# A change to a kernel

A Trainium2 kernel in raw Bass. Each change is traced through the code before it is run; then its result is given, and at the end why.

## The inputs

From the reference program:

~~~python
D_MODEL = 1024
BATCH = 1
SEQ = 512
DEPTH = 1
N_Q_HEADS = 8
N_KV_HEADS = 2
Q_PER_KV = N_Q_HEADS // N_KV_HEADS
HEAD_DIM = D_MODEL // 16
WINDOW = 128
BLOCK = 128
BRANCH_WIDTH = D_MODEL // 2
KV_WIDTH = N_KV_HEADS * HEAD_DIM
LRU_BLOCKS = 8
LRU_BLOCK_DIM = BRANCH_WIDTH // LRU_BLOCKS
CONV_WIDTH = 4
CONV_PAD = (2, 1)
LRU_C = 8.0
SSM_GROUP = 16
SSM_GROUPS = BRANCH_WIDTH // SSM_GROUP
SSM_STATE = 64
N_BRANCH = 3
IN_COLS = BRANCH_WIDTH + 2 * KV_WIDTH + 3 * BRANCH_WIDTH + N_BRANCH * D_MODEL
N_GROUPS = 4
EXPERTS_PER_GROUP = 4
TOP_K = 2
D_EXPERT = D_MODEL // 4
NORM_EPS = 1e-6
MASK_VALUE = -1e30
kernel_name = 'hybrid_gated_swa_rglru_s5_hmoe'
~~~

The reference program's inputs, by name, type and shape:

~~~text
x: float32 [1, 512, 1024]
norm1_g: float32 [1, 1024]
w_in: float32 [1, 1024, 5376]
attn_sink: float32 [1, 8]
lru_conv_w: float32 [1, 4, 512]
lru_conv_b: float32 [1, 512]
lru_w_r: float32 [1, 2, 8, 64, 64]
lru_b_r: float32 [1, 2, 512]
lru_w_i: float32 [1, 2, 8, 64, 64]
lru_b_i: float32 [1, 2, 512]
lru_lambda: float32 [1, 2, 512]
ssm_a_re: float32 [1, 2, 32, 64]
ssm_a_im: float32 [1, 2, 32, 64]
ssm_log_step: float32 [1, 2, 32]
ssm_b_re: float32 [1, 2, 32, 64, 16]
ssm_b_im: float32 [1, 2, 32, 64, 16]
ssm_c_re: float32 [1, 32, 16, 64]
ssm_c_im: float32 [1, 32, 16, 64]
ssm_d: float32 [1, 512]
ssm_w_glu: float32 [1, 512, 1024]
ssm_b_glu: float32 [1, 1024]
w_branch: float32 [1, 3, 512, 1024]
w_out: float32 [1, 1024, 1024]
norm2_g: float32 [1, 1024]
moe_w_group: float32 [1, 1024, 4]
moe_b_group: float32 [1, 4]
moe_w_expert: float32 [1, 1024, 16]
moe_b_expert: float32 [1, 16]
moe_w1: float32 [1, 4, 4, 1024, 256]
moe_w3: float32 [1, 4, 4, 1024, 256]
moe_w2: float32 [1, 4, 4, 256, 1024]
final_norm_g: float32 [1024]
~~~

## The kernel

This version passes the check below. Parts that the changes do not touch are left out, as marked.

~~~python
import numpy as np
import concourse.bass as bass
from concourse import mybir
from contextlib import ExitStack
T, D = 512, 1024
P = 128
NT, KT = T // P, D // P
NQ, NKV, HD = 8, 2, 64
GQ = NQ // NKV
BW = D // 2
CT = BW // P
NBR = 3
COL_K, COL_V = BW, BW + NKV * HD
COL_XR = BW + 2 * NKV * HD
COL_GR, COL_U = COL_XR + BW, COL_XR + 2 * BW
COL_GATE = COL_XR + 3 * BW
CONV = 4
LB = 64
LRU_C = 8.0
G, C, N = 32, 16, 64
L = 8
NC = T // L
GP = G // 2
E, FE, NGRP = 16, 256, 4
SLAB = 2048
ROUND = E * P
MAXR = T // P
KC = 4
KC_K = KT // KC
EPS = 1e-6
NEG = -1e30
SCALE = HD ** -0.5
K_ID, K_DIST, K_TRI, K_ONE, K_E128, K_REV, K_DLT, K_END = 0, 128, 512, 640, 768, 784, 800, 816
R_G1, R_CW, R_CB, R_BR, R_BI, R_LAM, R_BG, R_END = 0, 8, 24, 28, 36, 44, 52, 60
def constants():
    c = np.zeros((P, K_END), np.float32)
    p = np.arange(P)
# ... lines 38 to 49 left out
    def __init__(self, size):
        self.size, self.jobs = size, []
    def add(self, key, by):
        self.jobs.append((key, by))
    def index(self, key):
        return next(n for n, (k, _) in enumerate(self.jobs) if k == key)
    def emptied(self, n):
        by = self.jobs[n][1]
        return by, sum(1 for _, b in self.jobs[:n + 1] if b == by)
def key_blocks(nb):
    lo, hi = max(0, nb - 1), min(NT - 1, nb + 1)
    return lo, hi - lo + 1
SSM_STEPS = {
# ... lines 63 to 67 left out
C_POWERS = {(0, 0): 0, (0, 2): 1, (0, 6): 2, (2, 1): 3}
def gates_order():
    order = [("u", n) for n in range(CT)] + [("xr", n) for n in range(CT)] + ["k", "v"]
    order += [("gr", n) for n in range(CT)] + [("q", n) for n in range(CT)]
    return order + [("g", b, d) for b in (1, 0, 2) for d in range(KT)]
def plan():
# ... lines 74 to 90 left out
    for ct in range(CT):
        for j in range(2):
            big.add(("gr" if ct < 2 else "q", 2 * (ct % 2) + j), "a")
        for g4 in range(4):
            tp.add(("w", ct, g4), "a")
        for h in range(2):
            sc.add(("st", 2 * ct + h), "v")
        for i in range(GQ if ct == CT - 1 else 0):
            sc.add(("s", 0, i), "v")
        for w in range(2):
# ... lines 101 to 103 left out
    for d in range(KT):
        for i in range(GQ if d + 1 < KT else 0):
            sc.add(("s", d + 1, i), "v")
        for k in range(key_blocks(d // 2)[1]):
# ... lines 108 to 112 left out
    for b in (0, 2):
        for d in range(KT):
            big.add(("g", b, d), "a")
            if b == 0:
                big.add(("p", 0, d), "v")
            for step, ct in SSM_STEPS.get((b, d), []):
                if step == "K":
                    sc.add(("kf", ct), "v")
                    sc.add(("kb", ct), "v")
                if step == "Y1":
                    for h in range(2):
                        big.add(("y1", ct, h), "a")
                if step == "Y2":
                    tp.add(("y2", ct, 0), "v")
                    tp.add(("y2", ct, 1), "v")
                if step == "Y3":
                    tp.add(("y3", ct), "a")
    for n in range(CT):
# ... lines 131 to 143 left out
def hybrid_block(nc, x, norm1_g, w_in, attn_sink, conv_w, conv_b, w_r, b_r, w_i, b_i, lam,
                 a_re, a_im, log_step, b_re, b_im, c_re, c_im, d_skip, w_glu, b_glu, w_branch,
                 w_out, norm2_g, w_group, b_group, w_expert, b_expert, w1, w3, w2, final_g,
                 consts, token_ids, out, probe=None):
    f32, i32, f32r = mybir.dt.float32, mybir.dt.int32, mybir.dt.float32r
    ALU, ACT, AX = mybir.AluOpType, mybir.ActivationFunctionType, mybir.AxisListType
    MUL, ADD, SUB, MAX = ALU.mult, ALU.add, ALU.subtract, ALU.max
    BIG, TP, SC = plan()
    ORDER = gates_order()
    POOL_SPLITS = 12
    ctx = ExitStack()
    with ctx:
        def sb(name, shape, dt=f32):
            return ctx.enter_context(nc.sbuf_tensor(name, shape, dt))
        def sem(name):
            return ctx.enter_context(nc.semaphore(name))
        def bc(ap, axis, n):
            a = ap.unsqueeze(axis)
            shape = list(a.shape)
            shape[axis] = n
            return a.broadcast_to(shape)
        NSLOT = MAXR * ROUND
        slot_table = nc.dram_tensor("slot_table", [NSLOT + 2 * P, 2], i32, kind="Internal").ap()
        hn2_rows = nc.dram_tensor("hn2_rows", [T, D], f32, kind="Internal").ap()
        pair_rows = nc.dram_tensor("pair_rows", [2 * T, D], f32, kind="Internal").ap()
        HS = SLAB // 2
        WR, WP, WL = 2, 2, 8
        cst = sb("cst", [P, K_END])
        tok = sb("tok", [P, 2, NT, 2], i32)
        prm = sb("prm", [P, R_END])
        with ExitStack() as early:
            hnh = early.enter_context(nc.sbuf_tensor("hnh", [P, KT, T], f32r))
            hnl = early.enter_context(nc.sbuf_tensor("hnl", [P, KT, T], f32r))
            wplain = early.enter_context(nc.sbuf_tensor("wplain", [P, WP, HS], f32))
            wraw = early.enter_context(nc.sbuf_tensor("wraw", [P, WR, HS], f32))
            wh = early.enter_context(nc.sbuf_tensor("wh", [P, 2, HS], f32r))
            wl = early.enter_context(nc.sbuf_tensor("wl", [P, 2, HS], f32r))
        xres = sb("xres", [P, NT, D])
        h2 = sb("h2", [P, NT, D])
        with ExitStack() as experts:
            w13h = experts.enter_context(nc.sbuf_tensor("w13h", [P, 2, KT, FE], f32r))
            w13l = experts.enter_context(nc.sbuf_tensor("w13l", [P, 2, KT, FE], f32r))
            xgTh = experts.enter_context(nc.sbuf_tensor("xgTh", [P, 2, KT, P], f32r))
            xgTl = experts.enter_context(nc.sbuf_tensor("xgTl", [P, 2, KT, P], f32r))
        wlate = sb("wlate", [P, WL, HS])
        mix = sb("mix", [P, NT * D])
        act = sb("act", [P, 2 * CT * T])
        late = sb("late", [P, 2176])
        xrp = sb("xrp", [P, CT * (T + CONV - 1)])
        xc = sb("xc", [P, CT * T])
        r1 = sb("r1", [P, 6 * SLAB])
        X = sb("X", [P, 4 * GP * (NC + 1)])
        U = sb("U", [P, G * NC])
        bb = sb("bb", [P, 4, GP, C])
        cc = sb("cc", [P, 2, GP, C])
        pw = sb("pw", [P, 2, L + 1, 2 * GP])
        aa = sb("aa", [P, 2, 4, GP])
        sm = sb("sm", [P, 96])
        lt = sb("lt", [P, 4, 8])
        dskip = sb("dskip", [2 * C, GP])
        dd = sb("dd", [2 * C, GP, C])
        slot_i = sb("slot_i", [P, 2, NT], i32)
        idx = sb("idx", [P, 4, 2], i32)
        ntot = sb("ntot", [1, 1], i32)
        ident = cst[:, K_ID:K_ID + P]
        xt = r1[:, 0:4096].rearrange("p (t d) -> p t d", t=NT)
        xs = r1[:, 4096:8192].rearrange("p (t d) -> p t d", t=NT)
        mixed = mix[:, :].rearrange("p (k t) -> p k t", k=KT)
        oatt, olru = [act[:, i * 2048:(i + 1) * 2048].rearrange("p (c t) -> p c t", c=CT) for i in range(2)]
        ossm = U[:, :].rearrange("p (c t) -> p c t", c=CT)
        branch_in = (oatt, olru, ossm)
        uT = olru
# ... lines 216 to 255 left out
        bge = X[:, 2208:2228]
        blank = X[:, 2240:2368].bitcast(i32).rearrange("p (n c) -> p n c", c=2)
        h2T = late[:, 0:2048].rearrange("p (b k s) -> p b k s", b=2, k=KT)
        pair = (h2, mix[:, :].rearrange("p (t d) -> p t d", t=NT))
# ... lines 260 to 275 left out
        banks = {"big": [ctx.enter_context(nc.psum_tensor(f"big{i}", [P, 512], f32)) for i in range(4)],
                 "tp": [ctx.enter_context(nc.psum_tensor(f"tp{i}", [P, 512], f32)) for i in range(2)],
                 "sc": [ctx.enter_context(nc.psum_tensor(f"sc{i}", [P, 512], f32)) for i in range(2)]}
# ... lines 279 to 283 left out
        raw_in, plain_in, last_in = ([sem(f"{name}_in{i}") for i in range(n)]
                                     for name, n in (("raw", WR), ("plain", WP), ("last", WL)))
        x_hi = sem("x_hi")
        hi_ready, lo_pool, lo_dve = sem("hi_ready"), sem("lo_pool"), sem("lo_dve")
# ... lines 288 to 304 left out
        w13_hi, w13_lo, w13_used, idx_in, xg_in = sem("w13_hi"), sem("w13_lo"), sem("w13_used"), sem("idx_in"), [sem("xg_in0"), sem("xg_in1")]
        xg_turned, rows_hi, rows_lo, hid_full, silu_done, hh_ready = sem("xg_turned"), sem("rows_hi"), sem("rows_lo"), sem("hid_full"), sem("silu_done"), sem("hh_ready")
        hT_full, hT_ready, y_full, yb_a, yb_v = sem("hT_full"), sem("hT_ready"), sem("y_full"), sem("yb_a"), sem("yb_v")
        rows_out = [sem("rows_out0"), sem("rows_out1")]
# ... lines 309 to 313 left out
        def in_slab(key, col):
            raw_slabs.append((key, [(lambda w: w.rearrange("p (k c) -> p k c", k=KT), w_in_v[:, :, col:col + P])]))
        def q_slab(i):
            raw_slabs.append((("q", i), [
                (lambda w, h=h: w.rearrange("p (k h c) -> p k h c", k=KT, h=2)[:, :, h, :],
                 w_in_v[:, :, (h * GQ + i) * HD:(h * GQ + i + 1) * HD]) for h in range(2)]))
        def branch_slab(slabs, b, n):
            cols = slice(n * 256, n * 256 + 256)
            if b:
                parts = [(lambda w: w.rearrange("p (k c) -> p k c", k=CT),
                          w_branch[b].rearrange("(k p) c -> p k c", p=P)[:, :, cols])]
            else:
                parts = [(lambda w, h=h: w[h * HD:(h + 1) * HD].rearrange("p (k c) -> p k c", k=CT),
                          w_branch[0, h * GQ * HD:(h + 1) * GQ * HD].rearrange("(k p) c -> p k c", p=HD)[:, :, cols])
                         for h in range(2)]
            slabs.append((("p", b, n), parts))
# ... lines 330 to 349 left out
        def slab_count(slabs, n, slots):
            return 16 * sum(len(slabs[m][1]) for m in range(n % slots, n + 1, slots))
        def index_of(slabs, key):
            return next(n for n, (k, _) in enumerate(slabs) if k == key)
        def lo_done(m):
            return (lo_pool, m + 1) if m < POOL_SPLITS else (lo_dve, m - POOL_SPLITS + 1)
        def split_lo(eng, tensor_tensor, m):
            eng.wait_ge(hi_ready, m + 1)
            tensor_tensor(wl[:, m % 2, :], wraw[:, m % WR, :], wh[:, m % 2, :].bitcast(f32), SUB).then_inc(lo_done(m)[0], 1)
        def pe_bank(eng, ring, key):
            r = rings[ring]
            n = r.index(key)
            if n >= r.size:
                by, count = r.emptied(n - r.size)
                eng.wait_ge(free[ring, by], count)
            return banks[ring][n % r.size]
        def full_bank(eng, ring, key):
            r = rings[ring]
            n = r.index(key)
            eng.wait_ge(full[ring], n + 1)
            return banks[ring][n % r.size]
        def emptied(ring, key):
            by, count = rings[ring].emptied(rings[ring].index(key))
            return free[ring, by], count
        def slab_last_job(key):
            if key[0] == "p":
                return BIG.index(("p", key[1], 2 * key[2] + 1))
            if key[0] == "wo":
                return BIG.index(("wo", NT - 1, key[1]))
            if key[0] == "z":
                return BIG.index(("z0", key[1]))
            return BIG.index(key)
        block = ctx.enter_context(nc.Block())
        @block.sync
        def _(sp):
            for t in range(NT):
                sp.dma_start(xt[:, t, :], x[t * P:(t + 1) * P, :]).then_inc(x_in, 16)
            def load_slab(slabs, n, slots, ring, done):
                for shape, src in slabs[n][1]:
                    sp.dma_start(shape(ring[:, n % slots, :]), src).then_inc(done[n % slots], 16)
            def load_plain(n):
                if n >= WP:
                    sp.wait_ge(full["big"], slab_last_job(plain_slabs[n - WP][0]) + 1)
                load_slab(plain_slabs, n, WP, wplain, plain_in)
# ... lines 394 to 411 left out
            def expert_w13(e, h):
                for j, w in enumerate((w1, w3)):
                    src = w[bass.ds(e, 1)].rearrange("o (k p) f -> p (o k) f", p=P)
                    sp.dma_start(w13[h][:, j], src).then_inc(ew_in[3 * h + j], 16)
            def expert_w2(e, h):
                src = w2[bass.ds(e, 1)].rearrange("o (k p) f -> p (o k) f", p=P)
                sp.dma_start(w2s[h], src).then_inc(ew_in[3 * h + 2], 16)
# ... lines 419 to 422 left out
            for t in range(NT):
                sp.wait_ge(h2_ready, t + 1)
                sp.dma_start(hn2_rows[t * P:(t + 1) * P, :], h2[:, t, :]).then_inc(h2_out, 16)
            sp.wait_ge(w13_lo, KC)
            expert_w13(2, 0)
            sp.wait_ge(n_ready, 1)
            rest = sp.value_load(ntot[0:1, 0:1], min_val=E - 4, max_val=MAXR * E - 4)
            with sp.Fori(2, rest + 2, 2) as g:
                for h in range(2):
                    sp.wait_ge(w13_lo, (g + h) * KC)
                    expert_w13((g + (h + 1)) % E, 1 - h)
                    sp.wait_ge(y_full, g + (h - 1))
                    expert_w2((g + h) % E, h)
            sp.wait_ge(w13_lo, (rest + 2) * KC)
            expert_w13(E - 1, 1)
            sp.wait_ge(y_full, rest + 1)
            expert_w2(E - 2, 0)
            sp.wait_ge(y_full, rest + 2)
            expert_w2(E - 1, 1)
            sp.wait_ge(rows_out[0], rest * 8 + 32)
            sp.wait_ge(rows_out[1], rest * 8 + 32)
            sp.wait_ge(n_ready, 1)
            pairs = pair_rows.rearrange("(t p c) d -> t p c d", p=P, c=2)
# ... lines 446 to 453 left out
        def _(pool):
            steps = [0]
            def link(ins):
                steps[0] += 1
                ins.then_inc(pool_step, 1)
                pool.wait_ge(pool_step, steps[0])
# ... lines 460 to 462 left out
            for m in range(POOL_SPLITS):
                split_lo(pool, nc.gpsimd.tensor_tensor, m)
                if m == 1:
                    pool.wait_ge(full["tp"], TP.index(("x", KT - 1)) + 1)
                for h in range(2 * m - 2, 2 * m) if 1 <= m <= NQ // 2 else ():
                    nc.gpsimd.tensor_scalar(btab[:, h, :], cst[:, K_DIST:K_DIST + 3 * P],
                                            float(2.0 ** (-8.0 * (h + 1) / NQ)), None, MUL).then_inc(btab_ready, 1)
            pool.wait_ge(s5_tab, 1)
            pool.wait_ge(full["tp"], TP.index(("c", 1)) + 1)
            for ct in range(CT):
# ... lines 473 to 475 left out
                for d in range(2):
                    cols = slice(d * GP + 4 * ct, d * GP + 4 * ct + 4)
                    def power(r):
                        rows = pw[:, r, L - 1::-1, cols] if d == 0 else pw[:, r, 0:L, cols]
                        return bc(rows.rearrange("p j g -> p g j"), 3, C)
                    def b_of(r):
                        return bc(bb[:, 2 * d + r, 4 * ct:4 * ct + 4, :], 2, L)
# ... lines 483 to 490 left out
            pool.wait_ge(*emptied("sc", ("st", KT - 1)))
            with pool.Fori(1, NC - 1, 2) as s0:
                for h in range(2):
                    s = s0 + h
# ... lines 495 to 518 left out
            pool.wait_ge(zero_ready, 2)
            pool.dma_start(slot_table[0:NSLOT].rearrange("(p n) c -> p n c", p=P), blank).then_inc(slot_zero, 16)
            pool.wait_ge(slot_zero, 16)
            pool.wait_ge(full["big"], BIG.index(("wo", NT - 1, 1)) + 1)
            for c in range(KC):
                pool.wait_ge(w13_hi, c + 1)
                nc.gpsimd.tensor_tensor(w13l[:, :, KC_K * c:KC_K * (c + 1)], w13[0][:, :, KC_K * c:KC_K * (c + 1)],
                                        w13h[:, :, KC_K * c:KC_K * (c + 1)].bitcast(f32), SUB).then_inc(w13_lo, 1)
            pool.wait_ge(slots_ready, 2)
            for c in range(2):
                for t in range(NT):
                    pool.indirect_dma_start(slot_table, bass.IndirectOffsetOnAxis(ap=slot_i[:, c, t:t + 1], axis=0),
                                            tok[:, c, t, :], None).then_inc(slot_out, 16)
            pool.wait_ge(slot_out, 16 * 2 * NT)
            pool.wait_ge(h2_out, 16 * NT)
            pool.wait_ge(n_ready, 1)
            rest = pool.value_load(ntot[0:1, 0:1], min_val=E - 4, max_val=MAXR * E - 4)
            def gather(i, h, b):
                pool.dma_start(idx[:, b, :], slot_table[bass.ds(i * P, P), :]).then_inc(idx_in, 16)
                pool.wait_ge(idx_in, i * 16 + 16)
                pool.sem_inc(pool_pass, 1)
                pool.indirect_dma_start(xg[:, h, :], None, hn2_rows,
                                        bass.IndirectOffsetOnAxis(ap=idx[:, b, 0:1], axis=0)).then_inc(xg_in[h], 16)
            def scatter(i, h, b):
                pool.wait_ge(yb_a, i + 1)
                pool.wait_ge(yb_v, i + 1)
                pool.sem_inc(pool_pass, 1)
                pool.indirect_dma_start(pair_rows, bass.IndirectOffsetOnAxis(ap=idx[:, b, 1:2], axis=0), yb[:, h, :], None,
                                        bounds_check=2 * T - 1, oob_is_err=False).then_inc(rows_out[h], 16)
            gather(0, 0, 0)
            gather(1, 1, 1)
            with pool.Fori(0, rest, 4) as g:
                for j in range(4):
                    pool.wait_ge(xg_turned, g + (j + 1))
                    gather(g + (j + 2), j % 2, (j + 2) % 4)
                    scatter(g + j, j % 2, j)
            for j in range(4):
                if j < 2:
                    pool.wait_ge(xg_turned, rest + (j + 1))
                    gather(rest + (j + 2), j % 2, (j + 2) % 4)
                scatter(rest + j, j % 2, j)
        @block.tensor
        def _(pe):
            mmul = nc.tensor.matmul
            def turn(dst, src, n=P):
                return nc.tensor.transpose(dst, src, cst[0:n, K_ID:K_ID + n])
            def plain_weights(key):
                slabs, slots, ring, done = ((last_slabs, WL, wlate, last_in) if key[0] != "p" or key[1] == 2 else
                                            (plain_slabs, WP, wplain, plain_in))
                n = index_of(slabs, key)
                pe.wait_ge(done[n % slots], slab_count(slabs, n, slots))
                return ring[:, n % slots, :]
            def split_weights(key):
                m = ORDER.index(key)
                pe.wait_ge(*lo_done(m))
                return [w[:, m % 2, :].rearrange("p (k c) -> p k c", k=KT) for w in (wh, wl)]
            def channels(key, w, rhs, ks):
                bank = pe_bank(pe, "big", key)
                for k in range(ks):
                    ins = mmul(bank[:, :], w[:, k, :], rhs[:, k, :], start=(k == 0), stop=(k == ks - 1))
                ins.then_inc(full["big"], 1)
            def project(key):
                w = split_weights(key)
                bank = pe_bank(pe, "big", key)
                for k in range(KT):
                    mmul(bank[:, :], w[0][:, k, :], hnh[:, k, :], start=(k == 0), stop=False)
                    mmul(bank[:, :], w[0][:, k, :], hnl[:, k, :], start=False, stop=False)
                    ins = mmul(bank[:, :], w[1][:, k, :], hnh[:, k, :], start=False, stop=(k == KT - 1))
                ins.then_inc(full["big"], 1)
            def branch(b, d):
                w = plain_weights(("p", b, d // 2)).rearrange("p (k c) -> p k c", k=CT)
                channels(("p", b, d), w[:, :, (d % 2) * P:(d % 2 + 1) * P], branch_in[b], CT)
# ... lines 591 to 636 left out
            def scores(u):
                nb, h = u // 2, u % 2
                lo, n = key_blocks(nb)
                rows = slice(h * HD, (h + 1) * HD)
                for i in range(GQ):
                    bank = pe_bank(pe, "sc", ("s", u, i))
                    mmul(bank[:, 0:n * P], qT[rows, i, nb * P:(nb + 1) * P], kT[rows, lo * P:(lo + n) * P],
                         start=True, stop=True).then_inc(full["sc"], 1)
            pe.wait_ge(lru_w_in, 16 * 8)
            for ct in range(CT):
                for j in range(2):
                    project(("gr" if ct < 2 else "q", 2 * (ct % 2) + j))
                pe.wait_ge(wn_ready, 2 * ct + 2)
                for g4 in range(4):
# ... lines 651 to 700 left out
            def ssm_kernels(ct):
                pe.wait_ge(cp_ready, 2 * ct + 2)
                pe.wait_ge(bbd_ready, 2 * ct + 2)
                for name, d, off in (("kf", 0, 0), ("kb", 1, C)):
                    bank = pe_bank(pe, "sc", (name, ct))
                    for g4 in range(4):
                        for r in range(2):
                            ins = mmul(bank[0:2 * C, g4 * P:(g4 + 1) * P],
                                       bbd[:, 2 * d + r, g4].rearrange("p h c -> p (h c)"),
                                       cp[:, ct % 2, 2 * d + r, g4, off:off + P], start=(r == 0), stop=(r == 1))
                    ins.then_inc(full["sc"], 1)
# ... lines 712 to 728 left out
            def ssm_to_chunks(ct):
                pe.wait_ge(*emptied("big", ("y1", ct, 1)))
                for half in range(2):
                    bank = pe_bank(pe, "tp", ("y2", ct, half))
                    for g in range(4):
                        ins = turn(bank[0:NC, g * P:(g + 1) * P], y1[:, 4 * half + g, :])
                    ins.then_inc(full["tp"], 1)
            def ssm_to_channels(ct):
                for half in range(2):
                    pe.wait_ge(*emptied("tp", ("y2", ct, half)))
                bank = pe_bank(pe, "tp", ("y3", ct))
                for j in range(L):
                    ins = turn(bank[:, j * NC:(j + 1) * NC], y2[:, j].rearrange("p g c -> p (g c)"), NC)
                ins.then_inc(full["tp"], 1)
            steps = {"K": ssm_kernels, "Y1": ssm_products, "Y2": ssm_to_chunks, "Y3": ssm_to_channels}
            pe.wait_ge(*emptied("big", ("pv", KT - 1)))
            for b in (0, 2):
                for d in range(KT):
                    project(("g", b, d))
                    if b == 0:
                        branch(0, d)
                    for step, ct in SSM_STEPS.get((b, d), []):
                        if step in steps:
                            steps[step](ct)
            pe.wait_ge(*emptied("tp", ("y3", CT - 1)))
            for n in range(CT):
# ... lines 755 to 761 left out
            def turn_h2(t):
                pe.wait_ge(h2_ready, t + 1)
                for half in range(2):
                    bank = pe_bank(pe, "tp", ("h2", t, half))
                    for k in range(4):
                        ins = turn(bank[:, k * P:(k + 1) * P], h2[:, t, (4 * half + k) * P:(4 * half + k + 1) * P])
                    ins.then_inc(full["tp"], 1)
            def logits(t):
                for half in range(2):
                    pe.wait_ge(*emptied("tp", ("h2", t, half)))
                for k in range(KT):
                    ins = mmul(lb[:, t * (NGRP + E):(t + 1) * (NGRP + E)], h2T[:, t % 2, k, :], wge[:, k, :],
                               start=(k == 0), stop=(k == KT - 1))
                ins.then_inc(full["sc"] if t == NT - 1 else logits_done, 1)
            for t in range(NT):
                for h in range(2):
# ... lines 778 to 795 left out
            for t in range(NT + 1):
                for i in range(min(t + 1, NT)):
                    m = K_TRI if i == t else K_ONE
                    ins = mmul(rb[:, t * E:(t + 1) * E], cst[:, m:m + P], rt[7][:, i, :],
                               start=(i == 0), stop=(i == min(t, NT - 1)))
            ins.then_inc(full["sc"], 1)
            pe.wait_ge(n_ready, 1)
            rest = pe.value_load(ntot[0:1, 0:1], min_val=E - 4, max_val=MAXR * E - 4)
            def turn_rows(i, h, first):
                pe.wait_ge(xg_in[h], (i + (2 - h)) * 8)
                if not first:
                    pe.wait_ge(rows_lo, i)
                for k in range(KT):
                    ins = turn(banks["tp"][k // 4][:, (k % 4) * P:(k % 4 + 1) * P], xg[:, h, k * P:(k + 1) * P])
                ins.then_inc(xg_turned, 1)
            def hidden(i, h, first):
                pe.wait_ge(rows_lo, i + 1)
                if not first:
                    pe.wait_ge(hh_ready, i)
                bank = banks["sc"][0][:, :].rearrange("p (w f) -> p w f", w=2)
                for c in range(KC):
                    pe.wait_ge(w13_lo, i * KC + (c + 1))
                    for k in range(KC_K * c, KC_K * (c + 1)):
                        mmul(bank, xgTh[:, h, k, :], w13h[:, :, k], start=(k == 0), stop=False)
                        mmul(bank, xgTh[:, h, k, :], w13l[:, :, k], start=False, stop=False)
                        ins = mmul(bank, xgTl[:, h, k, :], w13h[:, :, k], start=False, stop=(k == KT - 1))
                    ins.then_inc(hid_full if c == KC - 1 else w13_used, 1)
            def outputs(i, h, second):
                pe.wait_ge(hh_ready, i + 1)
                for k in range(2):
                    ins = turn(banks["sc"][1][:, k * P:(k + 1) * P], hh[:, h, k * P:(k + 1) * P])
                ins.then_inc(hT_full, 1)
                pe.wait_ge(ew_in[3 * h + 2], (i + (2 - h)) * 8)
                pe.wait_ge(hT_ready, i + 1)
                if not second:
                    pe.wait_ge(yb_a, i - 1)
                    pe.wait_ge(yb_v, i - 1)
                w = w2s[h]
                for q in range(2):
                    for k in range(2):
                        ins = mmul(banks["big"][2 * h + q][:, :], hT[:, h, k, :], w[:, k, q * 512:(q + 1) * 512],
                                   start=(k == 0), stop=(k == 1))
                ins.then_inc(y_full, 1)
            turn_rows(0, 0, True)
            hidden(0, 0, True)
            turn_rows(1, 1, False)
            outputs(0, 0, True)
            hidden(1, 1, False)
            turn_rows(2, 0, False)
            outputs(1, 1, True)
            hidden(2, 0, False)
            with pe.Fori(3, rest + 3, 2) as g:
                for i, h in ((g, 1), (g + 1, 0)):
                    turn_rows(i, h, False)
                    outputs(i - 1, 1 - h, False)
                    hidden(i, h, False)
            turn_rows(rest + 3, 1, False)
            outputs(rest + 2, 0, False)
            hidden(rest + 3, 1, False)
            outputs(rest + 3, 1, False)
        @block.scalar
        def _(act_e):
            steps = [0]
            fn = nc.scalar.activation
            def link(ins):
                steps[0] += 1
                ins.then_inc(act_step, 1)
                act_e.wait_ge(act_step, steps[0])
            def emptying(ring, ins):
                ins.then_inc(free[ring, "a"], 1)
# ... lines 866 to 879 left out
            load(sink, attn_sink.partition_broadcast(P)).then_inc(prow_in, 16)
            load(dskip[:, :], d_skip.rearrange("(g q) -> q g", q=2 * C), allow_slow_non_contiguous=True).then_inc(dskip_in, 16)
            for w, src in enumerate((w_r, w_i)):
                for h in range(2):
# ... lines 884 to 903 left out
            def split_hi(m):
                if m < len(ORDER):
                    act_e.wait_ge(raw_in[m % WR], slab_count(raw_slabs, m, WR))
                    fn(wh[:, m % 2, :], wraw[:, m % WR, :], ACT.Copy).then_inc(hi_ready, 1)
            def projected(key, dst, f, **more):
                bank = full_bank(act_e, "big", key)
                emptying("big", fn(dst, bank[:, :], f, **more))
                split_hi(ORDER.index(key) + 2)
# ... lines 912 to 935 left out
            def softmax_exp(u):
                n = key_blocks(u // 2)[1]
                b = u % 2
                act_e.wait_ge(s_max, u + 1)
                for i in range(GQ):
                    fn(prs[b][:, i, 0:n * P], prs[b][:, i, 0:n * P], ACT.Exp, bias=anm[:, b, i:i + 1],
                       accum_out=asum[:, b, i:i + 1])
                fn(aes[:, b, :], aes[:, b, :], ACT.Exp).then_inc(s_exp, 1)
# ... lines 944 to 971 left out
            def gate(b, d):
                n = gate_n[0]
                gate_n[0] += 1
                if b == 2:
                    dst = sgate[:, d, :]
                else:
                    if n >= 2:
                        act_e.wait_ge(gate_used, n - 1)
                    dst = gbuf[:, n % 2, :]
                projected(("g", b, d), dst, ACT.Sigmoid)
# ... lines 982 to 994 left out
            def ssm_matrices(ct):
                act_e.wait_ge(kx_ready, ct + 1)
                for j in range(L):
                    for h in range(2):
                        load(mms[ct][j * C:(j + 1) * C].rearrange("p (g h) m -> p g h m", h=2)[:, :, h, :],
                             kx[h * C:(h + 1) * C, :, (L - 1 - j) * C:(L - 1 - j) * C + P]).then_inc(mm_in, 16)
            def ssm_products(ct):
                for h in range(2):
                    bank = full_bank(act_e, "big", ("y1", ct, h))
                    if ct:
                        act_e.wait_ge(full["tp"], TP.index(("y2", ct - 1, 1)) + 1)
                    emptying("big", fn(y1.rearrange("p (g h) k -> p g h k", h=2)[:, :, h, :],
                                       bank[:, 0:4 * NC].rearrange("p (g k) -> p g k", g=4), ACT.Copy))
            def ssm_to_channels(ct):
                bank = full_bank(act_e, "tp", ("y3", ct))
                emptying("tp", fn(xcv[:, ct, :].rearrange("p (k j) -> p j k", j=L),
                                  bank[:, :].rearrange("p (j k) -> p j k", j=L), ACT.Gelu_apprx_tanh))
            steps_of = {"M": ssm_matrices, "Y1": ssm_products, "Y3": ssm_to_channels}
            for b in (0, 2):
                for d in range(KT):
                    gate(b, d)
                    for step, ct in SSM_STEPS.get((b, d), []):
                        if step in steps_of:
                            steps_of[step](ct)
            for n in range(CT):
                bank = full_bank(act_e, "big", ("z1", n))
# ... lines 1021 to 1025 left out
            def h2_turned(t):
                bank = full_bank(act_e, "tp", ("h2", t, 0))
                if t >= 2:
                    act_e.wait_ge(logits_done, t - 1)
                emptying("tp", fn(h2T[:, t % 2, 0:4], bank[:, :].rearrange("p (k s) -> p k s", k=4), ACT.Copy))
# ... lines 1031 to 1038 left out
            h2_turned(NT - 1)
            def rows_in(i, h, second):
                act_e.wait_ge(xg_turned, i + 1)
                if not second:
                    act_e.wait_ge(hid_full, i - 1)
                for q in range(2):
                    fn(xgTh[:, h, 4 * q:4 * q + 4, :], banks["tp"][q][:, :].rearrange("p (k s) -> p k s", k=4),
                       ACT.Copy).then_inc(rows_hi, 1)
            def w13_parts(i, h, c, first=False):
                if c == 0:
                    act_e.wait_ge(ew_in[3 * h], (i + (2 - h)) * 8)
                    act_e.wait_ge(ew_in[3 * h + 1], (i + (2 - h)) * 8)
                if not first:
                    if c == KC - 1:
                        act_e.wait_ge(hid_full, i)
                    else:
                        act_e.wait_ge(w13_used, i * (KC - 1) + (c + 2 - KC))
                fn(w13h[:, :, KC_K * c:KC_K * (c + 1)], w13[h][:, :, KC_K * c:KC_K * (c + 1)], ACT.Copy).then_inc(w13_hi, 1)
            def silu(i, h, second):
                act_e.wait_ge(hid_full, i + 1)
                if not second:
                    act_e.wait_ge(hh_ready, i - 1)
                fn(sg[:, h, :], banks["sc"][0][:, 0:FE], ACT.Silu).then_inc(silu_done, 1)
            def rows_done(i, h):
                act_e.wait_ge(y_full, i + 1)
                act_e.wait_ge(rows_out[h], (i - h) * 8)
                fn(yb[:, h, 0:512], banks["big"][2 * h][:, :], ACT.Copy).then_inc(yb_a, 1)
            act_e.wait_ge(w_arg, 1)
            fn(rg[3], rg[2], ACT.Exp).then_inc(w_exp, 1)
            act_e.wait_ge(w_arg, 2)
            fn(rs[8], rs[7], ACT.Exp).then_inc(w_exp, 1)
            for c in range(KC):
                w13_parts(0, 0, c, first=True)
            act_e.wait_ge(n_ready, 1)
            rest = act_e.value_load(ntot[0:1, 0:1], min_val=E - 4, max_val=MAXR * E - 4)
            act_e.wait_ge(full["sc"], SC.index("rank") + 1)
            def step(i, h, second, first=False, last=False):
                rows_in(i, h, second)
                if not first:
                    rows_done(i - 1, 1 - h)
                if not last:
                    for c in range(KC - 1):
                        w13_parts(i + 1, 1 - h, c)
                silu(i, h, second)
                if not last:
                    w13_parts(i + 1, 1 - h, KC - 1)
            step(0, 0, True, first=True)
            step(1, 1, True)
            step(2, 0, False)
            with act_e.Fori(3, rest + 3, 2) as g:
                for i, h in ((g, 1), (g + 1, 0)):
                    step(i, h, False)
            step(rest + 3, 1, False, last=True)
            rows_done(rest + 3, 1)
            for t in range(NT):
                act_e.wait_ge(acc_ready, t + 1)
                fn(act[:, t * D:(t + 1) * D], xres[:, t, :], ACT.Square, accum_out=ssq3[:, t:t + 1]).then_inc(out_sq, 1)
                act_e.wait_ge(mean_ready, 2 + NT + t)
                fn(rstd3[:, t:t + 1], ssq3[:, t:t + 1], ACT.Sqrt).then_inc(out_root, 1)
        @block.vector
        def _(dve):
            steps = [0]
            tt, ts, stt = nc.vector.tensor_tensor, nc.vector.tensor_scalar, nc.vector.scalar_tensor_tensor
            def link(ins):
                steps[0] += 1
                ins.then_inc(dve_step, 1)
                dve.wait_ge(dve_step, steps[0])
            def emptying(ring, ins):
                ins.then_inc(free[ring, "v"], 1)
# ... lines 1108 to 1217 left out
            def rest_of(key):
                if ORDER.index(key) + 2 < len(ORDER):
                    split_lo(dve, tt, ORDER.index(key) + 2)
# ... lines 1221 to 1236 left out
            def softmax_scale(u):
                n = key_blocks(u // 2)[1]
                b = u % 2
                dve.wait_ge(s_exp, u + 1)
                link(tt(ard[:, b, :], asum[:, b, :], aes[:, b, :], ADD))
                link(nc.vector.reciprocal(ard[:, b, :], ard[:, b, :]))
                for i in range(GQ):
                    ins = ts(prs[b][:, i, 0:n * P], prs[b][:, i, 0:n * P], ard[:, b, i:i + 1], None, MUL)
                ins.then_inc(s_prob, 1)
# ... lines 1246 to 1310 left out
                    def power(r):
                        rows = pw[:, r, 0:L + 1, cols] if d == 0 else pw[:, r, L::-1, cols]
                        return bc(rows.rearrange("p j g -> p g j"), 3, C)
                    def c_of(r):
                        return bc(cc[:, r, 4 * ct:4 * ct + 4, :], 2, L + 1)
# ... lines 1316 to 1327 left out
            def lag_kernels(ct):
                kf = full_bank(dve, "sc", ("kf", ct))[0:2 * C, :].rearrange("p (g m) -> p g m", g=4)
                kb = full_bank(dve, "sc", ("kb", ct))[0:2 * C, :].rearrange("p (g m) -> p g m", g=4)
                if ct:
                    dve.wait_ge(mm_in, 16 * 2 * L * ct)
                link(nc.vector.tensor_copy(kx[:, :, (L - 1) * C:], kf))
                emptying("sc", tt(kx[:, :, (L - 1) * C:L * C], kx[:, :, (L - 1) * C:L * C], kb[:, :, (L - 1) * C:], ADD))
                emptying("sc", nc.vector.tensor_copy(kx[:, :, 0:(L - 1) * C], kb[:, :, 0:(L - 1) * C]))
                dve.wait_ge(*emptied("sc", ("kb", ct)))
                tt(kx[:, :, (L - 1) * C:L * C], kx[:, :, (L - 1) * C:L * C], dd[:, 4 * ct:4 * ct + 4, :], ADD).then_inc(kx_ready, 1)
            def ssm_to_chunks(ct):
                for half in range(2):
                    if ct and half == 0:
                        dve.wait_ge(full["tp"], TP.index(("y3", ct - 1)) + 1)
                    bank = full_bank(dve, "tp", ("y2", ct, half))
                    emptying("tp", nc.vector.tensor_copy(
                        y2[:, :, 4 * half:4 * half + 4, :].rearrange("p j g c -> p g j c"),
                        bank[0:NC, :].rearrange("p (g j c) -> p g j c", g=4, j=L)))
            link(nc.vector.memset(xrp[:, 1024:1536], 0.0))
            for b in (0, 2):
                for d in range(KT):
                    if (b, d) != (0, 0):
                        rest_of(("g", 0, d - 1) if b == 0 else ("g", 2, d - 1) if d else ("g", 0, KT - 1))
                    if (b, d) in C_POWERS:
                        c_powers(C_POWERS[b, d])
                    if b == 0:
                        gated(0, d)
                    for step, ct in SSM_STEPS.get((b, d), []):
                        if step == "K":
                            lag_kernels(ct)
                        if step == "Y2":
                            ssm_to_chunks(ct)
            for n in range(CT):
# ... lines 1361 to 1369 left out
            def h2_turned(t):
                bank = full_bank(dve, "tp", ("h2", t, 1))
                if t >= 2:
                    dve.wait_ge(logits_done, t - 1)
                emptying("tp", nc.vector.tensor_copy(h2T[:, t % 2, 4:8], bank[:, :].rearrange("p (k s) -> p k s", k=4)))
# ... lines 1375 to 1394 left out
            def top(mask, values, peak, score, rank, n):
                link(nc.vector.tensor_reduce(peak, values, AX.X, MAX))
                link(tt(score, values, bc(peak, 2, n), ALU.is_equal))
                link(tt(score, score, bc(cst[:, K_REV:K_REV + n], 1, NT), MUL))
                link(nc.vector.tensor_reduce(rank, score, AX.X, MAX))
                link(tt(mask, score, bc(rank, 2, n), ALU.is_equal))
# ... lines 1401 to 1432 left out
            nc.vector.tensor_copy(ntot[0:1, 0:1], rounds).then_inc(n_ready, 1)
            link(tt(rt[8], rt[8], rt[9], ADD))
            link(tt(rt[8], rt[8], bc(cst[:, K_E128:K_E128 + E], 1, NT), ADD))
            for c, mask in enumerate((rt[3], rt[5])):
                link(tt(rt[10], rt[8], mask, MUL))
                link(nc.vector.tensor_reduce(rs[5], rt[10], AX.X, ADD))
                nc.vector.tensor_copy(slot_i[:, c, :], rs[5]).then_inc(slots_ready, 1)
                dve.wait_ge(slots_ready, c + 1)
            rest = dve.value_load(ntot[0:1, 0:1], min_val=E - 4, max_val=MAXR * E - 4)
            def rows_in(i, h, second):
                for q in range(2):
                    dve.wait_ge(rows_hi, i * 2 + (q + 1))
                    ins = tt(xgTl[:, h, 4 * q:4 * q + 4, :], banks["tp"][q][:, :].rearrange("p (k s) -> p k s", k=4),
                             xgTh[:, h, 4 * q:4 * q + 4, :].bitcast(f32), SUB)
                ins.then_inc(rows_lo, 1)
            def w13_parts(i, h, c):
                dve.wait_ge(w13_hi, i * KC + (c + 1))
                tt(w13l[:, :, KC_K * c:KC_K * (c + 1)], w13[h][:, :, KC_K * c:KC_K * (c + 1)],
                   w13h[:, :, KC_K * c:KC_K * (c + 1)].bitcast(f32), SUB).then_inc(w13_lo, 1)
            def gated_hidden(i, h):
                dve.wait_ge(silu_done, i + 1)
                tt(hh[:, h, :], banks["sc"][0][:, FE:2 * FE], sg[:, h, :], MUL).then_inc(hh_ready, 1)
            def hidden_turned(i, h):
                dve.wait_ge(hT_full, i + 1)
                nc.vector.tensor_copy(hT[:, h].rearrange("p k s -> p (k s)"), banks["sc"][1][:, 0:2 * P]).then_inc(hT_ready, 1)
            def rows_done(i, h):
                dve.wait_ge(y_full, i + 1)
                dve.wait_ge(rows_out[h], (i - h) * 8)
                nc.vector.tensor_copy(yb[:, h, 512:1024], banks["big"][2 * h + 1][:, :]).then_inc(yb_v, 1)
            def step(i, h, second, first=False, last=False):
                rows_in(i, h, second)
                if not first:
                    hidden_turned(i - 1, 1 - h)
                    rows_done(i - 1, 1 - h)
                if not last:
                    for c in range(KC - 1):
                        w13_parts(i + 1, 1 - h, c)
                gated_hidden(i, h)
                if not last:
                    w13_parts(i + 1, 1 - h, KC - 1)
            dve.wait_ge(w13_lo, KC)
            step(0, 0, True, first=True)
            step(1, 1, True)
            step(2, 0, False)
            with dve.Fori(3, rest + 3, 2) as g:
                for i, h in ((g, 1), (g + 1, 0)):
                    step(i, h, False)
            step(rest + 3, 1, False, last=True)
            hidden_turned(rest + 3, 1)
            rows_done(rest + 3, 1)
            for t in range(NT):
                dve.wait_ge(yg_in[t], 32)
                for c in range(2):
                    src = pair[c][:, t, :]
                    ins = stt(xres[:, t, :], src, rs[11 + c][:, t:t + 1], xres[:, t, :], MUL, ADD)
                    if c:
                        ins.then_inc(acc_ready, 1)
                    else:
                        link(ins)
                dve.wait_ge(out_sq, t + 1)
# ... lines 1493 to 1496 left out
_LAYERED = ["norm1_g", "w_in", "attn_sink", "lru_conv_w", "lru_conv_b", "lru_w_r", "lru_b_r", "lru_w_i", "lru_b_i",
# ... lines 1498 to 1500 left out
def kernel(**inputs):
    import concourse.bacc as bacc
    from concourse.bass_utils import run_bass_kernel_spmd
    arrays = {"x": inputs["x"][0]}
# ... lines 1505 to 1513 left out
    for name, a in arrays.items():
        a = np.ascontiguousarray(a)
        ins[f"in_{name}"] = a
        args.append(nc.dram_tensor(f"in_{name}", a.shape, mybir.dt.from_np(a.dtype), kind="ExternalInput").ap())
    args.append(nc.dram_tensor("out_0", (T, D), mybir.dt.float32, kind="ExternalOutput").ap())
# ... lines 1519 to 1522 left out
~~~

## The check

Each version is built for the chip and then run in the instruction-level simulator with its race detector on. The run must end, and the outputs must be finite and agree with the reference within bounds. A version can fail by a data race, a semaphore race, a deadlock, NaN or inf, wrong values, a read of memory that it has not written, or a refusal by the build. The simulator fills memory that was never written with NaN and refuses most reads of bytes that still belong to an earlier tile.

## Change 1, to the kernel above

~~~diff
--- before.py
+++ after.py
@@ -163,7 +163,7 @@
             shape[axis] = n
             return a.broadcast_to(shape)
         NSLOT = MAXR * ROUND
-        slot_table = nc.dram_tensor("slot_table", [NSLOT + 2 * P, 2], i32, kind="Internal").ap()
+        slot_table = nc.dram_tensor("slot_table", [NSLOT + 3 * P, 2], i32, kind="Internal").ap()
         hn2_rows = nc.dram_tensor("hn2_rows", [T, D], f32, kind="Internal").ap()
         pair_rows = nc.dram_tensor("pair_rows", [2 * T, D], f32, kind="Internal").ap()
         HS = SLAB // 2
@@ -547,15 +547,15 @@
                                         bounds_check=2 * T - 1, oob_is_err=False).then_inc(rows_out[h], 16)
             gather(0, 0, 0)
             gather(1, 1, 1)
-            with pool.Fori(0, rest, 4) as g:
+            for i in range(2):
+                pool.wait_ge(xg_turned, i + 1)
+                gather(i + 2, i, i + 2)
+            with pool.Fori(2, rest + 2, 4) as g:
                 for j in range(4):
+                    scatter(g + (j - 2), j % 2, j)
                     pool.wait_ge(xg_turned, g + (j + 1))
-                    gather(g + (j + 2), j % 2, (j + 2) % 4)
-                    scatter(g + j, j % 2, j)
+                    gather(g + (j + 2), j % 2, j)
             for j in range(4):
-                if j < 2:
-                    pool.wait_ge(xg_turned, rest + (j + 1))
-                    gather(rest + (j + 2), j % 2, (j + 2) % 4)
                 scatter(rest + j, j % 2, j)
         @block.tensor
         def _(pe):
@@ -820,11 +820,14 @@
                         mmul(bank, xgTh[:, h, k, :], w13l[:, :, k], start=False, stop=False)
                         ins = mmul(bank, xgTl[:, h, k, :], w13h[:, :, k], start=False, stop=(k == KT - 1))
                     ins.then_inc(hid_full if c == KC - 1 else w13_used, 1)
-            def outputs(i, h, second):
+            def turn_hidden(i, h, first):
                 pe.wait_ge(hh_ready, i + 1)
+                if not first:
+                    pe.wait_ge(hT_ready, i)
                 for k in range(2):
                     ins = turn(banks["sc"][1][:, k * P:(k + 1) * P], hh[:, h, k * P:(k + 1) * P])
                 ins.then_inc(hT_full, 1)
+            def outputs(i, h, second):
                 pe.wait_ge(ew_in[3 * h + 2], (i + (2 - h)) * 8)
                 pe.wait_ge(hT_ready, i + 1)
                 if not second:
@@ -836,22 +839,29 @@
                         ins = mmul(banks["big"][2 * h + q][:, :], hT[:, h, k, :], w[:, k, q * 512:(q + 1) * 512],
                                    start=(k == 0), stop=(k == 1))
                 ins.then_inc(y_full, 1)
+            def step(i, h):
+                hidden(i, h, False)
+                turn_rows(i + 1, 1 - h, False)
+                outputs(i - 1, 1 - h, False)
+                turn_hidden(i, h, False)
             turn_rows(0, 0, True)
             hidden(0, 0, True)
             turn_rows(1, 1, False)
-            outputs(0, 0, True)
+            turn_hidden(0, 0, True)
             hidden(1, 1, False)
             turn_rows(2, 0, False)
+            outputs(0, 0, True)
+            turn_hidden(1, 1, False)
+            hidden(2, 0, False)
+            turn_rows(3, 1, False)
             outputs(1, 1, True)
-            hidden(2, 0, False)
+            turn_hidden(2, 0, False)
             with pe.Fori(3, rest + 3, 2) as g:
-                for i, h in ((g, 1), (g + 1, 0)):
-                    turn_rows(i, h, False)
-                    outputs(i - 1, 1 - h, False)
-                    hidden(i, h, False)
-            turn_rows(rest + 3, 1, False)
+                step(g, 1)
+                step(g + 1, 0)
+            hidden(rest + 3, 1, False)
             outputs(rest + 2, 0, False)
-            hidden(rest + 3, 1, False)
+            turn_hidden(rest + 3, 1, False)
             outputs(rest + 3, 1, False)
         @block.scalar
         def _(act_e):
@@ -1073,21 +1083,21 @@
             rest = act_e.value_load(ntot[0:1, 0:1], min_val=E - 4, max_val=MAXR * E - 4)
             act_e.wait_ge(full["sc"], SC.index("rank") + 1)
             def step(i, h, second, first=False, last=False):
-                rows_in(i, h, second)
-                if not first:
-                    rows_done(i - 1, 1 - h)
-                if not last:
-                    for c in range(KC - 1):
-                        w13_parts(i + 1, 1 - h, c)
+                for c in range(0 if last else KC - 1):
+                    w13_parts(i + 1, 1 - h, c)
                 silu(i, h, second)
                 if not last:
                     w13_parts(i + 1, 1 - h, KC - 1)
+                    rows_in(i + 1, 1 - h, first)
+                if not first:
+                    rows_done(i - 1, 1 - h)
+            rows_in(0, 0, True)
             step(0, 0, True, first=True)
             step(1, 1, True)
             step(2, 0, False)
             with act_e.Fori(3, rest + 3, 2) as g:
-                for i, h in ((g, 1), (g + 1, 0)):
-                    step(i, h, False)
+                step(g, 1, False)
+                step(g + 1, 0, False)
             step(rest + 3, 1, False, last=True)
             rows_done(rest + 3, 1)
             for t in range(NT):
@@ -1439,7 +1449,7 @@
                 nc.vector.tensor_copy(slot_i[:, c, :], rs[5]).then_inc(slots_ready, 1)
                 dve.wait_ge(slots_ready, c + 1)
             rest = dve.value_load(ntot[0:1, 0:1], min_val=E - 4, max_val=MAXR * E - 4)
-            def rows_in(i, h, second):
+            def rows_in(i, h):
                 for q in range(2):
                     dve.wait_ge(rows_hi, i * 2 + (q + 1))
                     ins = tt(xgTl[:, h, 4 * q:4 * q + 4, :], banks["tp"][q][:, :].rearrange("p (k s) -> p k s", k=4),
@@ -1459,26 +1469,25 @@
                 dve.wait_ge(y_full, i + 1)
                 dve.wait_ge(rows_out[h], (i - h) * 8)
                 nc.vector.tensor_copy(yb[:, h, 512:1024], banks["big"][2 * h + 1][:, :]).then_inc(yb_v, 1)
-            def step(i, h, second, first=False, last=False):
-                rows_in(i, h, second)
-                if not first:
-                    hidden_turned(i - 1, 1 - h)
-                    rows_done(i - 1, 1 - h)
-                if not last:
-                    for c in range(KC - 1):
-                        w13_parts(i + 1, 1 - h, c)
+            def step(i, h, first=False, last=False):
+                for c in range(0 if last else KC - 1):
+                    w13_parts(i + 1, 1 - h, c)
                 gated_hidden(i, h)
                 if not last:
                     w13_parts(i + 1, 1 - h, KC - 1)
+                    rows_in(i + 1, 1 - h)
+                if not first:
+                    rows_done(i - 1, 1 - h)
+                hidden_turned(i, h)
             dve.wait_ge(w13_lo, KC)
-            step(0, 0, True, first=True)
-            step(1, 1, True)
-            step(2, 0, False)
+            rows_in(0, 0)
+            step(0, 0, first=True)
+            step(1, 1)
+            step(2, 0)
             with dve.Fori(3, rest + 3, 2) as g:
-                for i, h in ((g, 1), (g + 1, 0)):
-                    step(i, h, False)
-            step(rest + 3, 1, False, last=True)
-            hidden_turned(rest + 3, 1)
+                step(g, 1)
+                step(g + 1, 0)
+            step(rest + 3, 1, last=True)
             rows_done(rest + 3, 1)
             for t in range(NT):
                 dve.wait_ge(yg_in[t], 32)
~~~

### Trace

1. Hunks in order.
 - `slot_table`: 128 more DRAM rows (`NSLOT + 3 * P`).
 - Pool: gathers 2 and 3 are peeled. The loop runs over `Fori(2, rest + 2, 4)` with `scatter(g + (j - 2))` ahead of `gather(g + (j + 2), j % 2, j)`. Touches `idx`, `xg`, `yb`, `xg_turned`, `rows_out`.
 - PE: `turn_hidden` is cut out of `outputs` (bank `sc[1]`, `hh`, `hT_full`) with a new wait on `hT_ready`. The order becomes hidden, turn_rows, outputs, turn_hidden.
 - ACT `step`: `rows_in(i + 1)` and `rows_done(i - 1)` move to the end; `rows_in(0)` is peeled.
 - DVE `step`: the same, with `hidden_turned(i)` last.

2. Trip counts on Pool. The fixed four slots and the tail fit `rest` a multiple of 4; the line computing `rounds` is left out. With `rest` = 12, g = 2, 6, 10. Gathers: 0, 1, peeled 2, 3, then 4..7, 8..11, 12..15. Scatters: 0..3, 4..7, 8..11, then the tail 12..15. Each round 0..15 is gathered and scattered once. The final SP wait `rest * 8 + 32` = 128 equals 8 scatters of 16 per parity.

3. Is any index out of range? With `rest` = 60 the last g is 58 and the last gather is 63, rows 8064..8191, inside the initialised `NSLOT` = 8192. A bound that ignores the step gives g = 61 and i = 66, ending at row 8576, exactly `NSLOT + 3 * P`. The added rows are never actually read.

4. Slots of `idx`. Gather i = g + j + 2 with g = 2 + 4m is 4 + 4m + j, slot j. Scatter 4m + j also uses slot j. Slot j is therefore refilled for round i + 4 only after scatter i has been issued, so no index is lost in program order.

5. Is that refill ordered against scatter's read of `idx[:, b, 1:2]`? Before the change, scatter G-4 was followed by gather G-1 with its `idx_in` wait, scatter G-3, then gather G. Now gather i + 4 follows scatter i with only `wait_ge(xg_turned, ...)` between; that wait concerns turn_rows(i + 2). No wait on `rows_out` stands there, in either version. Both instructions are on the Pool queue. The Trainium skill states that Q7 cores compute descriptors in software for DMAs issued from GpSimd, so the offset is consumed while scatter's descriptors are built, and the refill's descriptors are built by a later instruction. The skill does not say outright when the offset read ends. The new adjacency is therefore the tightest access in the change, resting on Pool's handling of its own descriptor work.

6. `xg` and its semaphore. Gather i + 2 writes `xg[:, h]` after `xg_turned >= i + 1`, hence after turn_rows(i): peeled values 1, 2, then 3, 4, 5, 6. turn_rows(i) has already waited for `xg_in[h]`, so only one gather per parity is in flight: thresholds 16, 32, 48 for i = 0, 2, 4. `idx_in` is waited after every index load.

7. Can Pool block PE? Pool: gathers 0..3, scatter 0, gather 4. Scatter 0 needs outputs(0), which PE reaches after turn_rows(2). Gather 2 is already issued. Generally outputs(i) follows turn_rows(i + 2), and gather(i + 2) is issued after scatter(i - 2), so scatter i never needs a later gather.

8. ACT and DVE against PE in trip i = 3. PE hidden(3) needs `rows_lo >= 4`, given by rows_in(3) at the end of step 2, and `w13_lo` 13..16, also step 2. ACT parts(4) wait `w13_used` 10, 11, 12, supplied by hidden(3). silu(3) waits `hid_full >= 4`; part 3 waits the same. rows_in(4) waits turn_rows(4), issued right after hidden(3). rows_done(2) waits outputs(2), which follows. hidden_turned(3) waits turn_hidden(3), last. The three orders agree, with no cycle.

9. Does outputs(i - 1) get its inputs? It waits `hT_ready >= i`, given by hidden_turned(i - 1) at the end of DVE step i - 1. turn_hidden(i) waits `hh_ready >= i + 1` from gated_hidden(i), before anything in that DVE step that depends on turn_hidden. Its wait `hT_ready >= i` keeps `sc[1]` from being overwritten before hidden_turned(i - 1) has read it.

10. Double buffers. `hT[:, h]`: hidden_turned(i) follows `hT_full`, and that transpose comes after outputs(i - 1), hence after outputs(i - 2), which read this half; the skill gives in-order completion of matmuls. `hh[:, h]`: gated_hidden(i) follows hidden(i), issued after turn_hidden(i - 1) and (i - 2). `sg` keeps `hh_ready >= i - 1`. `xgTh`: rows_in(2) waits `hid_full >= 1`; rows_in(1) takes `first` = True and touches an unused half. `xgTl` follows `rows_hi`, after that wait.

11. PSUM. `tp`: turn_rows(i + 1) waits `rows_lo >= i + 1`, which implies both readers of round i. `sc[0]`: hidden(i) waits `hh_ready >= i`. `big`: outputs(3) waits `yb_a`, `yb_v` >= 2, so rows_done(1) has emptied banks 2 and 3. ACT and DVE read separate `big` banks, and in `tp` DVE follows ACT bank by bank.

12. SP is unaltered but sees later `y_full`. At i it loads w13(i + 1), then waits `y_full >= i - 1`, that is outputs(i - 2), in PE step i - 1. That step needs w13(i - 1) and rows i, both available, plus w2(i - 2), loaded two turns before. The following SP loads, w2(i) and w13(i + 2), are not needed by it. No cycle.

13. The ends. In the last looped PE trip, step(rest + 2) turns rows rest + 3; ACT and DVE take them in step(rest + 2). The tail does hidden, outputs(rest + 2), turn_hidden, outputs(rest + 3). DVE does gated_hidden, rows_done(rest + 2), hidden_turned(rest + 3), rows_done(rest + 3). Each wait has one matching increment; `rows_out` gains scatter i + 2 only after rows_done(i + 2) has consumed scatter i.

14. No wait lacks its increment and no buffer is reused early by these counts. The riskiest access is the refill of `idx[:, b, :]` right after scatter's offset read. It is closed by the queue position of `scatter(g + (j - 2), j % 2, j)` ahead of `gather(g + (j + 2), j % 2, j)` and Pool's descriptor building; if the detector treats that read as lasting beyond its instruction, a data race would come first. The forecast is a pass, with that doubt kept.

Verdict before the run: it passes the check (chance of passing: 73 in 100).

### Result

The version failed with a data race.

~~~text
RaceCondition: Single-core race (core 0)
WRITE(idx) without proper synchronization with prior op READ(idx) that updates rows_out0 to 16, but this WRITE only waited on rows_out0 >= 0. The current op is SDMA packets on SWDGE queue 0 (qPoolDynamic) engines 0,1,2,3,4,5,6,7,8,9,10,11,12,13,14,15 (#24 on engine 0).
Prior Instruction I-595 :  PL DMACopy out=[dt.float32@pair_rows_set:[[1024, 1024], [1, 1024]]] in=[dt.float32@U_set:[[2048, 128], [1, 1024]], dt.int32@idx_set+1:[[8, 128], [1, 1]], R[Pool_val_1023_593]] queue=qPoolDynamic mode=Copy oob_is_err=False cce_op=AluOpType.bypass single_packet=False ant_dge_precooked=False  update:S[rows_out0]+=16
Current Instruction I-607 :  PL DMACopy out=[dt.int32@idx_set:[[8, 128], [1, 2]], R64[Pool_bcreg0_lo:Pool_bcreg0_hi]] in=[dt.int32@slot_table_set:R[Pool_tmp_605][[2, 128], [1, 2]], R64[Pool_bcreg0_lo:Pool_bcreg0_hi]] queue=qPoolDynamic mode=Copy oob_is_err=True cce_op=AluOpType.bypass single_packet=False ant_dge_precooked=False  update:S[idx_in]+=16
~~~

## Trying a fix

The message names scatter 0 (I-595, which reads `idx_set+1`, the scatter column of slot 0, and raises `rows_out0` to 16) against the index load of gather 4 (I-607), which rewrites slot 0 having waited only for `rows_out0 >= 0`. Step 5 saw this adjacency, but took the read as finished when descriptors are built. Before the change, gather 3 stood between them, and its `idx_in` wait showed every engine past the earlier scatter. `gather(g + (j + 2), j % 2, j)`, moved directly behind the scatter, lost that. The refill must wait for scatter s = g + j - 2: (s + 2 - h) * 8 = (g + j - j % 2) * 8. Waiting in the loop covers all four slots; the peeled gathers fill unused ones.

~~~diff
--- before.py
+++ after.py
@@ -555,4 +555,5 @@
                     scatter(g + (j - 2), j % 2, j)
                     pool.wait_ge(xg_turned, g + (j + 1))
+                    pool.wait_ge(rows_out[j % 2], (g + (j - j % 2)) * 8)
                     gather(g + (j + 2), j % 2, j)
             for j in range(4):
~~~

The waits ask for 16, 16, 32, 32 in the first trip, exactly the full counts after scatters 0 to 3, so each slot is refilled only after its reader has completed. The awaited scatter is already issued and needs nothing further from Pool, so no cycle arises; the next increment of the same semaphore comes from a later Pool instruction. The remaining risk is a second fault in the reordered PE, ACT and DVE steps, which the first race stopped short of showing. Chance of passing: 88 in 100.

The patched version passed the check.

The run confirms that the added wait removes the reported race and that no second fault shows in the check; the patched version was not run on a chip. It cures the fault and keeps the reordering. It gives up overlap between a scatter in flight and the next index load and gather, since it waits for the whole scatter where only the offset read matters. No run tested the other hunks alone.

## Why change 1 failed

Within one ring, a later packet's write comes after an earlier packet's read, but the message ties the offset read to `rows_out0` reaching 16, so place on Pool's queue alone does not order the refill. Before the change, gather 3's `idx_in` wait (64) covered a load issued behind scatter 0 on every engine's ring. Harm on a chip is unclear: the Trainium skill's DMA page has Q7 cores building the descriptors.

The trace in hindsight. Step 5 found the right pair and dropped it; step 14 repeated the error. The Trainium skill's DMA page gives the completion semaphore as the ordering available between DMAs, and the DMA in `scatter` increments only `rows_out[h]` on completion.

Step 5 is right that no `rows_out` wait stood there "in either version", but the versions differ in another wait, which an earlier sentence of the same step named: gather G-1 "with its `idx_in` wait" came after scatter G-4. After the change the last `idx_in` wait, in gather 3, comes before scatter 0 is issued.

Step 4's "no index is lost in program order" settles issue order only. The counts of steps 2 and 3 hold on a recount, including 128 for the final SP wait at `rest` = 12 and row 8576 for the pessimistic bound.

To carry over. When DMA issues on one queue are reordered, find for each buffer that a DMA reads, as data or as offsets, and a later DMA may rewrite what orders the rewrite, such as a wait, before it, for the full count of that reader, or, as here before the change, of a DMA issued behind it on every ring that the reader uses. A wait that is merely taken after the reader was issued, but counts only earlier DMAs, does not order the rewrite. A wait on some other DMA may have supplied that order only through its place in the old sequence.
